# A change to a kernel

A Trainium2 kernel in Tile for eight cores. Each change is traced through the code before it is run; then its result is given, and at the end why.

## The reference

~~~python
import jax, jax.numpy as jnp
from jax import lax
import numpy as np
D_MODEL = 2048
BATCH = 1
SEQ = 256
DEPTH = 1
CHUNK = 64
D_HGRN = D_MODEL // 2
HGRN_HEAD_DIM = 128
HGRN_HEADS = D_HGRN // HGRN_HEAD_DIM
D_POOL = D_MODEL - D_HGRN
POOL_WINDOWS = (2, 4, 8, 16)
N_POOL_GROUPS = len(POOL_WINDOWS)
POOL_GROUP_DIM = D_POOL // N_POOL_GROUPS
D_IN = 4 * D_HGRN + D_POOL
D_FF = 5632
RMS_EPS = 1e-6
kernel_name = "hymba_style_hgrn2_pool_macaron_block"
def rmsnorm(x, gain):
    x32 = x.astype(jnp.float32)
    y = x32 * lax.rsqrt(jnp.mean(x32 * x32, axis=-1, keepdims=True) + RMS_EPS)
    return (y * gain.astype(jnp.float32)).astype(x.dtype)
def swiglu(h, w_gate, w_up, w_down):
    return (jax.nn.silu(h @ w_gate) * (h @ w_up)) @ w_down
def hgrn2_mixer(q, f_logit, i, g, lb, g_norm):
    b_sz, t_len, _ = q.shape
    n_chunks = t_len // CHUNK
    f = lb.astype(jnp.float32) + (1.0 - lb.astype(jnp.float32)) * jax.nn.sigmoid(f_logit.astype(jnp.float32))
    log_f = jnp.log(f)
    k = 1.0 - f
    def to_chunks(a):
        a = a.astype(jnp.float32).reshape(b_sz, n_chunks, CHUNK, HGRN_HEADS, HGRN_HEAD_DIM)
        return a.transpose(1, 0, 3, 2, 4)
    qs, ks, vs, gs = to_chunks(q), to_chunks(k), to_chunks(i), to_chunks(log_f)
    causal = jnp.tril(jnp.ones((CHUNK, CHUNK), dtype=bool))
    def step(state, xs):
        qc, kc, vc, gc = xs
        cum = jnp.cumsum(gc, axis=2)
        diff = cum[:, :, :, None, :] - cum[:, :, None, :, :]
        decay = jnp.exp(jnp.where(causal[None, None, :, :, None], diff, -jnp.inf))
        scores = jnp.einsum('bhtd,bhsd,bhtsd->bhts', qc, kc, decay)
        o_intra = jnp.einsum('bhts,bhsv->bhtv', scores, vc)
        o_inter = jnp.einsum('bhtk,bhkv->bhtv', qc * jnp.exp(cum), state)
        last = cum[:, :, -1:, :]
        new_state = jnp.exp(last[:, :, 0, :])[..., None] * state + jnp.einsum(
            'bhsk,bhsv->bhkv', kc * jnp.exp(last - cum), vc)
        return new_state, o_intra + o_inter
    state0 = jnp.zeros((b_sz, HGRN_HEADS, HGRN_HEAD_DIM, HGRN_HEAD_DIM), jnp.float32)
    _, o = lax.scan(step, state0, (qs, ks, vs, gs))
    o = o.transpose(1, 0, 3, 2, 4).reshape(b_sz, t_len, HGRN_HEADS, HGRN_HEAD_DIM)
    o = rmsnorm(o, g_norm).reshape(b_sz, t_len, D_HGRN)
    return (o * jax.nn.silu(g.astype(jnp.float32))).astype(q.dtype)
def pool_mixer(u, w_pool, pool_scale):
    t_len = u.shape[1]
    u32 = u.astype(jnp.float32)
    pos = jnp.arange(t_len, dtype=jnp.int32)
    outs = []
    for gi, w in enumerate(POOL_WINDOWS):
        seg = u32[..., gi * POOL_GROUP_DIM:(gi + 1) * POOL_GROUP_DIM]
        csum = jnp.cumsum(seg, axis=1)
        csum_prev = jnp.pad(csum, ((0, 0), (w, 0), (0, 0)))[:, :t_len]
        count = jnp.minimum(pos + 1, w).astype(jnp.float32)[None, :, None]
        pooled = (csum - csum_prev) / count - seg
        outs.append(jnp.einsum('btc,cd->btd', pooled, w_pool[gi].astype(jnp.float32)))
    y = jnp.concatenate(outs, axis=-1) * pool_scale.astype(jnp.float32)
    return y.astype(u.dtype)
def setup_float32(seed: int = 0) -> dict:
    key = jax.random.key(0)
    ks = jax.random.split(key, 20)
    n = jax.random.normal
    def gain(k, d):
        return 1.0 + 0.02 * n(k, (DEPTH, d), jnp.float32)
    return {
        "x": n(ks[0], (BATCH, SEQ, D_MODEL), jnp.float32),
        "ffn1_pre_g": gain(ks[1], D_MODEL),
        "ffn1_w_gate": n(ks[2], (DEPTH, D_MODEL, D_FF), jnp.float32) * D_MODEL ** -0.5,
        "ffn1_w_up": n(ks[3], (DEPTH, D_MODEL, D_FF), jnp.float32) * D_MODEL ** -0.5,
        "ffn1_w_down": n(ks[4], (DEPTH, D_FF, D_MODEL), jnp.float32) * D_FF ** -0.5,
        "ffn1_post_g": gain(ks[5], D_MODEL),
        "mix_pre_g": gain(ks[6], D_MODEL),
        "w_in": n(ks[7], (DEPTH, D_MODEL, D_IN), jnp.float32) * D_MODEL ** -0.5,
        "hgrn_lb_logits": n(ks[8], (DEPTH + 1, D_HGRN), jnp.float32),
        "hgrn_g_norm": gain(ks[9], HGRN_HEAD_DIM),
        "w_pool": n(ks[10], (DEPTH, N_POOL_GROUPS, POOL_GROUP_DIM, POOL_GROUP_DIM), jnp.float32) * POOL_GROUP_DIM ** -0.5,
        "pool_scale": gain(ks[11], D_POOL),
        "w_out": n(ks[12], (DEPTH, D_MODEL, D_MODEL), jnp.float32) * D_MODEL ** -0.5,
        "mix_post_g": gain(ks[13], D_MODEL),
        "ffn2_pre_g": gain(ks[14], D_MODEL),
        "ffn2_w_gate": n(ks[15], (DEPTH, D_MODEL, D_FF), jnp.float32) * D_MODEL ** -0.5,
        "ffn2_w_up": n(ks[16], (DEPTH, D_MODEL, D_FF), jnp.float32) * D_MODEL ** -0.5,
        "ffn2_w_down": n(ks[17], (DEPTH, D_FF, D_MODEL), jnp.float32) * D_FF ** -0.5,
        "ffn2_post_g": gain(ks[18], D_MODEL),
    }
def reference_float32(x, ffn1_pre_g, ffn1_w_gate, ffn1_w_up, ffn1_w_down, ffn1_post_g,
              mix_pre_g, w_in, hgrn_lb_logits, hgrn_g_norm, w_pool, pool_scale,
              w_out, mix_post_g, ffn2_pre_g, ffn2_w_gate, ffn2_w_up, ffn2_w_down,
              ffn2_post_g):
    lb_all = jnp.cumsum(jax.nn.softmax(hgrn_lb_logits.astype(jnp.float32), axis=0), axis=0)
    split_at = [D_HGRN, 2 * D_HGRN, 3 * D_HGRN, 4 * D_HGRN]
    for l in range(DEPTH):
        h = swiglu(rmsnorm(x, ffn1_pre_g[l]), ffn1_w_gate[l], ffn1_w_up[l], ffn1_w_down[l])
        x = x + 0.5 * rmsnorm(h, ffn1_post_g[l])
        h = rmsnorm(x, mix_pre_g[l])
        proj = h @ w_in[l]
        q, f_logit, i, g, u = jnp.split(proj, split_at, axis=-1)
        y_rec = hgrn2_mixer(q, f_logit, i, g, lb_all[l], hgrn_g_norm[l])
        y_pool = pool_mixer(u, w_pool[l], pool_scale[l])
        y = jnp.concatenate([y_rec, y_pool], axis=-1) @ w_out[l]
        x = x + rmsnorm(y, mix_post_g[l])
        h = swiglu(rmsnorm(x, ffn2_pre_g[l]), ffn2_w_gate[l], ffn2_w_up[l], ffn2_w_down[l])
        x = x + 0.5 * rmsnorm(h, ffn2_post_g[l])
    return x
_drawn_inputs = setup_float32
def setup_float32(seed=0):
    import zlib
    import numpy as np
    out = dict(_drawn_inputs(seed))
    spreads = {}
    factors = {'ffn1_pre_g': 3.28,
     'ffn1_post_g': 4.731,
     'hgrn_g_norm': 24.148,
     'pool_scale': 18.369,
     'mix_post_g': 10.977,
     'ffn2_pre_g': 18.521,
     'ffn2_post_g': 35.168}
    for name, (base, spread) in spreads.items():
        noise = np.random.default_rng([zlib.crc32(name.encode()), seed]).standard_normal(out[name].shape)
        drawn = base * np.exp(spread * noise) if base else spread * noise
        out[name] = __import__('jax').numpy.asarray(drawn.astype(out[name].dtype))
    for name, factor in factors.items():
        out[name] = (out[name] * factor).astype(out[name].dtype)
    return out
def setup_inputs():
    return {k: jnp.asarray(v).astype(jnp.bfloat16) for k, v in setup_float32(0).items()}
def reference(**inputs):
    out = reference_float32(**{k: v.astype(jnp.float32) for k, v in inputs.items()})
    return jax.tree.map(lambda v: v.astype(jnp.bfloat16), out)
~~~

## The kernel

This version passes the check below. Parts that the changes do not touch are left out, as marked.

~~~python
import numpy as np
import ml_dtypes
from contextlib import ExitStack
import concourse.tile as tile
import concourse.bass as bass
from concourse import mybir
BF = mybir.dt.bfloat16
F32 = mybir.dt.float32
ALU = mybir.AluOpType
ACT = mybir.ActivationFunctionType
ENG = mybir.EngineType
GROUPS = [list(range(8))]
EPS = 1e-6
POOL_W = (2, 4, 8, 16)
def input_shard_spec():
    ax = ("core_a", "core_b", "hbm")
    return {
        "ffn1_w_gate": (None, None, ax),
        "ffn1_w_up": (None, None, ax),
# ... lines 20 to 26 stand in the diff
    }
def _consts():
    n = 128
    u = np.arange(n)[:, None]
    t = np.arange(n)[None, :]
    cols = [np.eye(n)]
    sel = np.zeros((128, 128), np.float32)
    for p in range(128):
        sel[p // 16, p] = 1.0
    cols.append(sel)
    for lv in range(7):
        m = 1 << lv
        same = (u // (2 * m)) == (t // (2 * m))
        cols.append(same & ((u % (2 * m)) < m) & ((t % (2 * m)) >= m))
    cols.append(u == t)
    cst = np.concatenate([np.asarray(c, np.float32) for c in cols], axis=1).astype(ml_dtypes.bfloat16)
    ones = (u % 16 == t % 16).astype(np.float32) / 2048.0
    pt = np.zeros((8, n, 3 * n), np.float32)
    for core in range(8):
        w = POOL_W[core // 2]
        ss = np.arange(2 * n)[:, None]
        tt = np.arange(2 * n)[None, :]
        p = ((ss <= tt) & (ss > tt - w)) / np.minimum(tt + 1, w) - (ss == tt)
# ... lines 50 to 55 left out
class Sched:
    def __init__(self):
        self.free = dict(T=0.0, V=0.0, A=0.0, G=0.0, N=0.0)
        self.now = 0.0
# ... lines 60 to 63 left out
    def spawn(self, gen, prio, at=0.0):
        self.n += 1
        th = [gen, prio, self.n, None, at]
        self.step(th, None)
# ... lines 68 to 81 left out
    def set(self, key, t):
        self.flags[key] = t
        for th in self.parked.pop(key, ()):
            th[3], th[4] = "N", max(self.now, t)
            self.q.append(th)
    def run(self):
        while self.q:
            best = min(self.q, key=lambda th: (max(th[4], self.free[th[3]]), th[1], th[2]))
            self.q.remove(best)
            self.now = max(self.now, best[4], self.free[best[3]])
            self.cur = best[1]
            if best[3] == "T":
                gap = self.now - self.free["T"]
                if gap > 0.6:
                    self.filler(int(0.6 * gap / 0.27))
            self.step(best, self.now)
        assert not self.parked, list(self.parked)
def kernel(tc, ins, outs):
# ... lines 100 to 105 left out
    V, A, G, T, D = nc.vector, nc.scalar, nc.gpsimd, nc.tensor, nc.sync
    with ExitStack() as es:
        wp = es.enter_context(tc.tile_pool(name="w", bufs=1))
        sp = es.enter_context(tc.tile_pool(name="s", bufs=1))
        tp = es.enter_context(tc.tile_pool(name="t", bufs=2))
        px = tc.tile_pool(name="x", bufs=1)
        xp = px.__enter__()
        pp = es.enter_context(tc.tile_pool(name="ps", bufs=8, space=bass.MemoryType.PSUM))
        def bank(shape, dt=F32):
            return pp.tile(shape, dt, name="bank", tag="bank")
        gu = wp.tile([128, 16, 1408], BF, name="gu")
        wd = wp.tile([128, 6, 2048], BF, name="wd")
        win = wp.tile([128, 16, 768], BF, name="win")
        wo = wp.tile([128, 2, 2048], BF, name="wo")
        xb = [xp.tile([128, 2048], BF, name=f"xb{h}") for h in range(2)]
        cst = sp.tile([128, C_N], BF, name="cst")
# ... lines 122 to 131 stand in the diff
        paced = []
        def load(o, i, depth=None):
            ins_ = D.dma_start(out=o, in_=i)
            if depth and len(paced) >= depth:
                tc.add_manual_dep(
                    ins_.ins,
                    paced[-depth].ins.name,
                    mybir.DependencyInfo(mybir.DependencyClass.Sync, mybir.DependencyReason.DATA),
                    reason="pace",
                )
            paced.append(ins_)
        def load_gu(n, k0, k1, depth=None):
            for k in range(k0, k1):
# ... lines 145 to 156 stand in the diff
            for k in range(0, 16, 4):
                load(win[:, k : k + 4, o : o + n], wv[:, k : k + 4, bass.ds(c0, n)], depth)
        def load_wo(depth):
            for c in range(2):
                for j in range(2):
                    load(wo[:, j, c * 1024 : (c + 1) * 1024], ins["w_out"][0][bass.ds(pid * 128 + j * 1024, 128), c * 1024 : (c + 1) * 1024], depth)
        A.dma_start(out=cst[:, 0:256], in_=cst_d[:, 0:256])
        A.dma_start(out=gp16[:], in_=ins["ffn1_pre_g"][0].rearrange("(k p) -> k p", p=128))
        for c in range(2):
            load(xb[0][:, c * 1024 : (c + 1) * 1024], ins["x"][0, 0:128, c * 1024 : (c + 1) * 1024])
        load_gu(1, 0, 4)
        load(xb[1][:], ins["x"][0, 128:256])
        load_gu(1, 4, 9)
        pid = D.partition_id()
        grp = nc.s_assert_within(pid >> 1, 0, 3)
        load_gu(1, 9, 10)
        load(ones[:], ones_d[:, :])
        load_gu(1, 10, 11)
        for h in range(2):
# ... lines 176 to 182 stand in the diff
        load_gu(1, 15, 16)
        wd1 = ins["ffn1_w_down"][0]
        for k in range(6):
            p = 128 if k < 5 else 64
            load(wd[0:p, k], wd1[k * 128 : k * 128 + p], 4)
            if k == 1:
                load(lbl[:], ins["hgrn_lb_logits"][:, :])
                load(psc[:], ins["pool_scale"][:, :])
            if k == 3:
                load(gnb[:], ins["hgrn_g_norm"][:].partition_broadcast(128))
        load_win(4, 0)
        load_win(4, 1)
        load_win(4, 2)
# ... lines 196 to 219 stand in the diff
        xres = [xsb[:, 0], xsb[:, 1]]
        xg = [None, None]
        gx = [None, None]
        mix = {}
        S = Sched()
        LAT = 0.2
        def op(eng, ready, dur, fn):
            now = yield (eng, ready)
            fn()
            S.free[eng] = now + dur
            return now + dur + LAT
        def mm(n):
            return n / 1950.0
        def v1(n):
            return 0.075 + n * 1.04e-3
        def v2(n):
            return 0.075 + n * 0.52e-3
        def ac(n):
            return 0.09 + n * 0.83e-3
        def gp(n):
            return 0.12 + n * 2.0e-3
        def either(ready, n, fv, fa):
            if max(S.free["A"], ready) <= max(S.free["V"], ready):
                t = yield from op("A", ready, ac(n), fa)
            else:
                t = yield from op("V", ready, v1(n), fv)
            return t
        def copy_any(ready, n, o, i):
            t = yield from either(ready, n, lambda: V.tensor_copy(o, i), lambda: A.copy(o, i))
            return t
        def rms_pow(ready, ms_ap, scale, eps, r, n=1):
            v = tp.tile([128, n], F32, name=f"rv{n}")
            t = yield from op(
                "V", ready, v1(n), lambda: V.tensor_scalar(out=v[:], in0=ms_ap, scalar1=scale, scalar2=eps, op0=ALU.mult, op1=ALU.add)
            )
            m = mhalf[:] if n == 1 else mhalf[:].to_broadcast([128, n])
            t = yield from op("G", t, 0.45 + 2e-3 * n, lambda: G.tensor_tensor(out=r, in0=v[:], in1=m, op=ALU.pow))
            return t
# ... lines 258 to 260 left out
        def x_quad(h, q, ready):
            box = {}
            def f():
                box["ps"] = bank([128, 4, 128], BF)
                for j in range(4):
                    kt = q * 4 + j
                    T.transpose(box["ps"][:, j], xb[h][:, kt * 128 : (kt + 1) * 128], ident)
            t = yield from op("T", ready, 4 * mm(128), f)
            def fv():
                V.tensor_tensor(
                    out=xT1[h][:, q * 4 : q * 4 + 4],
                    in0=box["ps"][:],
                    in1=gT[:, q * 4 : q * 4 + 4].unsqueeze(2).to_broadcast([128, 4, 128]),
                    op=ALU.mult,
                )
            def fa():
                for j in range(4):
                    kt = q * 4 + j
                    A.activation(xT1[h][:, kt], box["ps"][:, j], ACT.Copy, scale=gT[:, kt : kt + 1])
            S.spawn(x_evac(h, q, t, fv, fa), h - 4)
        def x_evac(h, q, t, fv, fa):
            if q % 2 == 0:
                t = yield from op("V", t, v1(512), fv)
            else:
# ... lines 285 to 291 stand in the diff
            t = yield from rms_pow(t, ss[:], 1.0 / 2048, EPS, r[:])
            S.set(("r", 0, h), t)
            mix["r", 0, h] = r[:]
        CW = (256, 256, 192)
        def ffn(st, h, lhs, k_major):
            banks = [None] * 3
            def gmm(k, c):
                if banks[c] is None:
                    banks[c] = bank([128, 512])
                w = CW[c]
# ... lines 302 to 308 left out
            hT = tp.tile([128, 6, 128], BF, name="hT")
# ... lines 310 to 315 left out
                if k_major:
                    order = [(k, c) for k in range(16) for c in range(3)]
            seen = set()
            for k, c in order:
                if st == 0 and c == 0 and k % 4 == 0:
                    yield ("flag", ("xT", h, k // 4))
                t = yield from op("T", arr["gu", st, k], mm(2 * CW[c]), lambda: gmm(k, c))
# ... lines 323 to 328 stand in the diff
                if k == 0:
                    boxes[c]["b"] = bank([128, 512])
                T.matmul(boxes[c]["b"][:], lhsT=hT[:, k], rhs=wd[:, k, c * 512 : (c + 1) * 512], start=k == 0, stop=k == 5)
            order = [(c, k) for c in range(4) for k in range(6)]
            if (st, h) == (0, 0):
                order = [(c, k) for k in range(6) for c in range(4)]
            if h == 1:
                order = [(c, k) for k0, k1 in ((0, 4), (4, 6)) for c in (0, 1) for k in range(k0, k1)] + order[12:]
# ... lines 337 to 346 stand in the diff
            else:
                t = yield from copy_any(t, 512, y[:, c * 512 : (c + 1) * 512], b[:])
            S.set(("y", st, h, c), t)
        def h_chunk(st, h, c, b, hT, t):
            w, o = CW[c], c * 256
            sg = tp.tile([128, 256], BF, name="sg")
            yield ("flag", ("r", st, h))
            r = mix["r", st, h]
            t = yield from op("A", max(t, S.now), ac(w), lambda: A.activation(sg[:, 0:w], b[:, 0:w], ACT.Silu, scale=r))
            t = yield from op(
                "V",
                t,
                v1(w) + 0.06,
                lambda: V.scalar_tensor_tensor(
                    out=hh[h][:, o : o + w], in0=b[:, w : 2 * w], scalar=r, in1=sg[:, 0:w], op0=ALU.mult, op1=ALU.mult
# ... lines 362 to 374 stand in the diff
                yield from op("A", S.now + 2.0, 1.3, lambda: A.activation(dz[:], eps4[:], ACT.Sqrt))
        def c_send(st, h, y):
            total = 0
            for c in range(4):
                yield ("flag", ("y", st, h, c))
                if c == 0:
                    continue
                b0 = 0 if c == 1 else 2 * c
                piece = a2a[h][b0 * 16 : (c + 1) * 32]
                src = y[:, b0 * 256 : (c + 1) * 512].rearrange("p (b c) -> p b c", c=256)
                def f():
                    return cc.remote_dma_broadcast_einops(
                        piece, src, remote_sem=semof["a", st, h], rearrange="R (S p) b c -> S (b p) R c"
                    )
                incs = []
                t = yield from op("G", S.now, 0.3, lambda: incs.append(f()))
                total += incs[0]
            cc.wait_inc(semof["a", st, h], total, acquire=[a2a[h][:]])
            S.spawn(chain(st, h, S.now + (2.1 if st else 2.6)), h - 6)
        def c_gather(st, h, o, i, t, pat="R p f -> S p R f", **kw):
            def f():
                inc = cc.remote_dma_broadcast_einops(o, i, remote_sem=semof["g", st, h], repeat=pat, **kw)
                cc.wait_inc(semof["g", st, h], inc, acquire=[o])
# ... lines 398 to 404 stand in the diff
                for i in range(8):
                    T.matmul(box["s"][:], lhsT=ident, rhs=a[:, i], start=i == 0, stop=i == 7)
            t3 = yield from op("T", t, 8 * mm(256), fs)
            s3 = box["s"]
            junk = tp.tile([128, 256], BF, name="jk")
            s4 = stt4[h][:, st % 2]
            t = yield from op("A", t3, ac(256) + 0.1, lambda: A.activation(junk[:], s3[:], ACT.Square, accum_out=s4[:, 0:1]))
            yield ("flag", "setup1")
            S.spawn(chain_side(st, h, s3, t3, box, s4), h - 6)
            def f():
# ... lines 415 to 444 stand in the diff
            if st == 0:
                yield ("flag", ("side", st, h))
            w = sp.tile([128, 3], F32, name=f"w{h}")
            def fw():
                m = box["mp"]
                V.tensor_scalar(out=w[:, 0:1], in0=m[:, 1:2], scalar1=r[:], scalar2=m[:, 0:1], op0=ALU.mult, op1=ALU.add)
                V.tensor_scalar(out=w[:, 1:2], in0=w[:, 0:1], scalar1=r[:], scalar2=m[:, 2:3], op0=ALU.mult, op1=ALU.add)
            r1 = sp.tile([128, 1], F32, name=f"rx{st}{h}")
            v = tp.tile([128, 1], F32, name="rv1")
            tr = max(t, S.now)
            def fr1():
                t = yield from op("V", max(tr, S.now), 0.33, fw)
                t = yield from op(
# ... lines 458 to 460 left out
                    lambda: V.tensor_scalar(out=v[:], in0=w[:, 1:2], scalar1=0.0, scalar2=EPS, op0=ALU.max, op1=ALU.add),
                )
                tg = yield from op("G", t, 0.5, lambda: G.tensor_tensor(out=r1[:], in0=v[:], in1=mhalf[:], op=ALU.pow))
                return t, tg, r1
            if st == 0:
                t, tg, _ = yield from fr1()
            xn = tp.tile([128, 256], BF, name="xn")
            xp_ = tp.tile([128, 256], F32, name="xpre") if st == 0 else xn
            yield ("flag", ("xg", st, h))
            yield ("flag", ("yg2", st, h))
            t = yield from op(
                "V",
                max((t if st == 0 else tr) - LAT, S.now),
                v1(256),
                lambda: V.scalar_tensor_tensor(out=xp_[:], in0=box["yg2"][:], scalar=r[:], in1=xg[h][:], op0=ALU.mult, op1=ALU.add),
            )
            if st == 0:
                t = yield from op(
                    "V", tg, 0.2, lambda: V.tensor_scalar(out=xn[:], in0=xp_[:], scalar1=r1[:], scalar2=None, op0=ALU.mult)
                )
            else:
                S.spawn(chain_r1(st, h, fr1), h - 5)
            def ft():
                box["ps"] = bank([128, 2, 128], BF)
                for ct in range(2):
                    T.transpose(box["ps"][:, ct], xn[:, ct * 128 : (ct + 1) * 128], ident)
            t = yield from op("T", t, 2 * mm(128), ft)
            m = tp.tile([128, 16, 2, 8], BF, name="m")
            t = yield from op(
                "V",
                t,
                0.2,
                lambda: V.tensor_copy(m[:].rearrange("p t c b -> p c b t"), box["ps"][:].rearrange("p c (b t) -> p c b t", b=8)),
            )
            t = yield from c_gather(st, h, ag[h][:], m[:].rearrange("p t c b -> p (t c b)"), t)
            S.set(("ag", st, h), t)
            t = S.now + 0.5
# ... lines 498 to 503 stand in the diff
            def f():
                inc = cc.remote_dma_broadcast_einops(
                    rtok[h][:], r1[:], remote_sem=semof["r", h], repeat="R (b t) c -> S (R t) b c", sizes=dict(b=8)
                )
                cc.wait_inc(semof["r", h], inc, acquire=[rtok[h][:]])
            t = yield from op("G", t, 0.3, f)
            mix["r", 2, h] = rtok[h][:, 0]
            S.set(("r", 2, h), t + 3.0)
# ... lines 512 to 520 stand in the diff
            S.spawn(chain_yg2(st, h, yg, yg2, t), h - 6)
            ta = yield from op("A", t, ac(256) + 0.1, lambda: A.activation(junk[:], yg[:], ACT.Square, accum_out=s4[:, 2:3]))
            yield ("flag", ("xg", st, h))
            tv = yield from op(
                "V",
                t - LAT,
                v1(256) + 0.1,
                lambda: V.scalar_tensor_tensor(
                    out=junk2[:], in0=s3[:], scalar=2.0, in1=gx[h][:], op0=ALU.mult, op1=ALU.mult, accum_out=s4[:, 1:2]
                ),
            )
            yield ("flag", ("xg", st, h))
            def f():
                box["mp"] = bank([128, 3])
                T.matmul(box["mp"][:], lhsT=ones[:], rhs=s4[:, 1:4], start=True, stop=True)
            tm = yield from op("T", max(ta, tv), 0.1, f)
            S.set(("side", st, h), tm)
        def chain_yg2(st, h, yg, yg2, t):
            t = yield from op("G", t, gp(256), lambda: G.tensor_tensor(out=yg2[:], in0=yg[:], in1=gall[:, 2 * st + 1], op=ALU.mult))
            S.set(("yg2", st, h), t)
        def make_xg(st, h, x, t):
            w = sp.tile([128, 256], F32, name=f"xg{h}")
            junk = tp.tile([128, 256], BF, name="jk3")
            yield from op(
                "A", t, ac(256) + 0.1, lambda: A.activation(junk[:], x, ACT.Square, accum_out=stt4[h][:, st % 2, 3:4])
            )
            t = yield from op("G", t, gp(256), lambda: G.tensor_tensor(out=w[:], in0=x, in1=gall[:, 2 * st + 1], op=ALU.mult))
            xg[h] = w
            w2 = sp.tile([128, 256], F32, name=f"gx{h}")
            t = yield from op("G", t, gp(256), lambda: G.tensor_tensor(out=w2[:], in0=x, in1=gall[:, 2 * st], op=ALU.mult))
            gx[h] = w2
            S.set(("xg", st, h), t)
        def lhs_ag(h):
            def f(k):
                b, ct = k // 2, k % 2
                return ag[h][:].rearrange("p r (t j) -> p (r t) j", j=16)[:, :, ct * 8 + b]
            return f
        def setup0():
            V.memset(warm[:], 0.0)
            A.activation(hh[0][:, 0:8], warm[:, 0:8], ACT.Silu)
            V.memset(mhalf[:], -0.5)
            V.memset(eps4[:], 4.0 * EPS)
            wb = bank([128, 512])
            for _ in range(5):
                T.matmul(wb[:], lhsT=warm[:, 0:128], rhs=warm[:], start=True, stop=True)
# ... lines 566 to 578 stand in the diff
                    T.matmul(
                        box["b"][:], lhsT=cst[0:8, C_SEL : C_SEL + 128], rhs=g5[:, i0:i1].rearrange("p a b -> p (a b)"), start=True, stop=True
                    )
                t1 = yield from op("T", t, mm(512), f)
                yield from copy_any(t1, 512, gall[:, i0:i1].rearrange("p a b -> p (a b)"), box["b"][:])
            t1 = S.now
            for h in range(2):
                S.spawn(make_xg(0, h, xsb[:, h], t1), 3)
            S.set("setup1", S.now + 1)
        def setup2(t):
            box = {}
            def f():
                box["l"] = bank([128, 2], BF)
                T.transpose(box["l"][:], lbl[:], ident[0:2, 0:2])
                box["p"] = bank([128, 1])
# ... lines 594 to 601 left out
            def f1():
                V.tensor_copy(l[:], box["l"][:])
                V.tensor_copy(pscT[:], box["p"][:])
                V.tensor_tensor(out=d[:], in0=l[:, 0:1], in1=l[:, 1:2], op=ALU.subtract)
            t = yield from op("V", t, 0.4, f1)
            t = yield from op("A", t, 0.2, lambda: A.activation(d[:], d[:], ACT.Tanh, scale=0.5))
            def f2():
                V.tensor_scalar(out=B[:], in0=d[:], scalar1=-0.25, scalar2=0.25, op0=ALU.mult, op1=ALU.add)
                V.tensor_scalar(out=Ac[:], in0=d[:], scalar1=0.25, scalar2=0.75, op0=ALU.mult, op1=ALU.add)
                V.tensor_scalar(out=nB[:], in0=d[:], scalar1=0.25, scalar2=-0.25, op0=ALU.mult, op1=ALU.add)
# ... lines 612 to 618 left out
        def mt(shape, dt, name):
            return mix["pool"].tile(shape, dt, name=name)
# ... lines 621 to 634 left out
        def m_prod(h, fb, t):
# ... lines 636 to 655 left out
            for lv in range(7):
# ... lines 657 to 662 left out
                kl, _ = sides(kT[:])
                _, qr = sides(qT[:])
                xkl, _ = sides(xk[h][:, lv])
                _, xqr = sides(xq[h][:, lv])
# ... lines 667 to 677 left out
                t = yield from op("V", t - LAT, v1(128), lambda: V.tensor_tensor(out=xq[h][:, 7], in0=P[:], in1=qT[:], op=ALU.mult))
# ... lines 679 to 681 left out
        def m_state(h, t):
            kl = mt([128, 128], BF, "kl")
            t = yield from op("G", t, 0.38, lambda: G.tensor_tensor(out=kl[:], in0=mix["Sx", h][:], in1=mix["kT", h][:], op=ALU.mult))
# ... lines 685 to 692 left out
            def f2():
                box["c"] = bank([128, 128])
                T.matmul(box["c"][:], lhsT=klt[:], rhs=mix["v", h][:], start=True, stop=True)
            t = yield from op("T", t, mm(128), f2)
            stt = sp.tile([128, 128], BF, name="state")
# ... lines 698 to 708 left out
            t1 = yield from op("G", max(t1, arr["gnb"]), gp(128), lambda: G.tensor_tensor(out=gs[:], in0=gs[:], in1=gnb[:], op=ALU.mult))
# ... lines 710 to 714 left out
        def m_pool(h, b, t):
# ... lines 716 to 722 left out
            def f1():
                box["p"] = bank([128, 2, 128])
                for c in range(2):
                    T.matmul(box["p"][:, c], lhsT=u[:, c * 128 : (c + 1) * 128], rhs=ptm[:, h], start=True, stop=h == 0)
                    if h == 1:
                        T.matmul(box["p"][:, c], lhsT=mix["u", 0][:, c * 128 : (c + 1) * 128], rhs=ptm[:, 2], start=False, stop=True)
# ... lines 729 to 731 left out
            def f2():
                box["y"] = bank([128, 128])
                for c in range(2):
                    T.matmul(box["y"][:], lhsT=wpl[:, c], rhs=pl[:, c], start=c == 0, stop=c == 1)
# ... lines 736 to 739 left out
        def mixer(h):
# ... lines 741 to 796 left out
            junk = mt([128, 128], BF, "jo")
            sso = mt([128, 1], F32, "sso")
            t = yield from op("A", t, ac(128) + 0.1, lambda: A.activation(junk[:], ob[:], ACT.Square, accum_out=sso[:]))
            ro = sp.tile([128, 1], F32, name=f"ro{h}")
            t = yield from rms_pow(t, sso[:], 1.0 / 128, EPS, ro[:])
            yr = mt([128, 128], BF, "yr")
            yield ("flag", ("gs", h))
            t = yield from op(
                "V",
                t,
                v1(128),
                lambda: V.scalar_tensor_tensor(out=yr[:], in0=ob[:], scalar=ro[:], in1=mix["gs", h][:], op0=ALU.mult, op1=ALU.mult),
            )
            def ft():
                box["t"] = bank([128, 128], BF)
                T.transpose(box["t"][:], yr[:], ident)
            t = yield from op("T", t, mm(128), ft)
            t = yield from op("V", t, v1(128), lambda: V.tensor_copy(oT[:, 0], box["t"][:]))
            yield ("flag", ("pool", h))
            t = max(t, S.now)
            y = tp.tile([128, 2048], BF, name="ysb")
            for c in range(4):
                def fw(j):
                    if j == 1:
                        box["w"] = bank([128, 512])
                    T.matmul(box["w"][:], lhsT=oT[:, j], rhs=wo[:, j, c * 512 : (c + 1) * 512], start=j == 1, stop=j == 0)
                for j in (1, 0):
                    t1 = yield from op("T", max(t, arr["wo"]), mm(512), lambda: fw(j))
                S.spawn(evac(1, h, c, y, box["w"], t1), h - 4)
            yield from c_send(1, h, y)
        def late_loads():
            yield ("flag", ("gu done", 0, 1))
            load_gu(2, 0, 16, 4)
            px.__exit__(None, None, None)
# ... lines 831 to 853 stand in the diff
        arr["wo"] = 60.0
        with tc.manual_schedule(engines={ENG.PE, ENG.DVE, ENG.Activation, ENG.Pool, ENG.SP}):
            setup0()
            S.free["T"] = 2.6
            S.filler = filler
            S.spawn(x_prep(0, (2.8, 3.6)), 0)
            S.spawn(x_prep(1, (9.7, 9.7)), 1)
            S.spawn(x_stats(0, 6.5), 2)
            S.spawn(x_stats(1, 11.5), 2)
            S.spawn(setup1(30.0), 1)
# ... lines 864 to 869 stand in the diff
~~~

## The check

Each version is built for the chip and then run in the instruction-level simulator with its race detector on. The run must end, and the outputs must be finite and agree with the reference within bounds. A version can fail by a data race, a semaphore race, a deadlock, NaN or inf, wrong values, a read of memory that it has not written, or a refusal by the build. The simulator fills memory that was never written with NaN and refuses most reads of bytes that still belong to an earlier tile. Tile gives a tile its slot at its first write; tiles of one tag take their slots in the order in which the code first writes them, while other ready work may be reordered; a deadlock over slots is found when the kernel is built. The race detector takes semaphore waits and drains, with what follows from them, as order. Queue order serves between TensorE's matmuls and transposes, except in the row-tile case below; on another engine it does not order a compute instruction's write after an earlier compute instruction's read, whatever the distance. It also counts as data races, when nothing orders them, two engines on one PSUM bank and 32-partition quadrant, reads included; two matmuls from different row tiles of one tiling mode into one bank and quadrant; and two Pool instructions in which different Q7 cores both read or both write the same 16 partitions, the cores being counted from each operand's start partition. A wait on an engine's compute instruction covers its earlier compute instructions. Most reads of SBUF or PSUM bytes last written under another tensor's name are refused, padding included.

## Change 1, to the kernel above

~~~diff
--- before.py
+++ after.py
@@ -20,7 +20,7 @@
         "ffn1_w_down": (None, ax, None),
         "ffn2_w_gate": (None, None, ax),
         "ffn2_w_up": (None, None, ax),
-        "ffn2_w_down": (None, ax, None),
+        "ffn2_w_down": (None, None, ax),
         "w_pool": (None, ("core_a", "core_b"), None, "hbm"),
         "pool_scale": (None, ax),
         "hgrn_lb_logits": (None, ax),
@@ -122,10 +122,11 @@
         ident = cst[:, 0:128]
         gp16 = sp.tile([16, 128], BF, name="gp16")
         ones = sp.tile([128, 128], F32, name="ones")
-        g5 = sp.tile([8, 5, 256], BF, name="g5")
+        g5 = sp.tile([8, 4, 256], BF, name="g5")
         xsb = sp.tile([128, 2, 256], BF, name="xsb")
         lbl = sp.tile([2, 128], BF, name="lbl")
         gnb = sp.tile([128, 128], BF, name="gnb")
+        gp2 = sp.tile([128, 256], BF, name="gp2")
         psc = sp.tile([1, 128], BF, name="psc")
         ptm = sp.tile([128, 3, 128], BF, name="ptm")
         wpl = sp.tile([128, 2, 128], BF, name="wpl")
@@ -145,12 +146,14 @@
                 for j, w in enumerate(("gate", "up")):
                     src = ins[f"ffn{n}_w_{w}"][0].rearrange("(k p) f -> p k f", p=128)
                     load(gu[:, k, j * 704 : (j + 1) * 704], src[:, k], depth)
-        def load_wd(n, depth=None):
-            src = ins[f"ffn{n}_w_down"][0]
-            for c in range(2):
-                for k in range(6):
-                    p = 128 if k < 5 else 64
-                    load(wd[0:p, k, c * 1024 : (c + 1) * 1024], src[k * 128 : k * 128 + p, c * 1024 : (c + 1) * 1024], depth)
+        wd2 = win[:].rearrange("p k f -> p (k f)").rearrange("p (r f) -> p r f", r=8)
+        def load_wd2(depth=None):
+            src = ins["ffn2_w_down"][0].rearrange("(r q) f -> r q f", r=8)
+            for c in range(3):
+                p = 96 if c == 2 else 128
+                sc = src[:, 256 * c : 256 * c + 2 * p].rearrange("r (p k) f -> p r (k f)", k=2)
+                for r in range(0, 8, 2):
+                    load(wd2[0:p, r : r + 2, c * 512 : (c + 1) * 512], sc[:, r : r + 2], depth)
         wv = ins["w_in"][0].rearrange("(k p) c -> p k c", p=128)
         def load_win(depth, i):
             o, n, c0 = ((0, 128, pid * 128 + 1024), (128, 128, pid * 128), (256, 128, pid * 128 + 2048), (384, 128, pid * 128 + 3072), (512, 256, grp * 256 + 4096))[i]
@@ -176,7 +179,7 @@
             xv = ins["x"][0][bass.ds(pid * 16 + h * 128, 16), :].rearrange("t (b c) -> b t c", b=8)
             load(xsb[:, h], xv)
             load_gu(1, 11 + h, 12 + h)
-        for i, nm in enumerate(("ffn1_post_g", "mix_pre_g", "mix_post_g", "ffn2_pre_g", "ffn2_post_g")):
+        for i, nm in enumerate(("ffn1_post_g", "mix_pre_g", "mix_post_g", "ffn2_pre_g")):
             load(g5[:, i], ins[nm][0].rearrange("(b c) -> b c", b=8))
             if i % 2:
                 load_gu(1, 13 + i // 2, 14 + i // 2)
@@ -196,24 +199,29 @@
         load_win(4, 3)
         load(cst[:, 256:], cst_d[:, 256:])
         load_win(4, 4)
+        load(gp2[:], ins["ffn2_post_g"][0][bass.ds(pid * 256, 256)].partition_broadcast(128))
         load(ptm[:].rearrange("p a b -> p (a b)"), pt_d[:, :, :].rearrange("g p c -> (g p) c")[bass.ds(pid * 128, 128), :])
         load(wpl[:], ins["w_pool"][0, 0].rearrange("(j p) d -> p j d", p=128))
         load_wo(4)
         a2a = [sp.tile([128, 8, 256], BF, name=f"a2a{h}") for h in range(2)]
         ag = [sp.tile([128, 8, 256], BF, name=f"ag{h}") for h in range(2)]
         rtok = [sp.tile([128, 8, 1], F32, name=f"rtok{h}") for h in range(2)]
+        sst = [sp.tile([128, 8, 1], F32, name=f"sst{h}") for h in range(2)]
+        x2f = a2a
+        hag = [[wd[:, h * 3 + c].rearrange("p (r f) -> p r f", r=8) for c in range(3)] for h in range(2)]
         cc = es.enter_context(
-            tc.collective(replica_groups=GROUPS, shared_outs=[t[:] for t in a2a + ag + rtok], sems=14)
+            tc.collective(replica_groups=GROUPS, shared_outs=[t[:] for t in a2a + ag + rtok + sst + [wd]], sems=20)
         )
-        keys = [(kind, st, h) for st in range(3) for h in range(2) for kind in ("a", "g")]
-        semof = dict(zip(keys + [("r", 0), ("r", 1)], cc.sems))
+        keys = [(kind, st, h) for st in range(2) for h in range(2) for kind in ("a", "g")]
+        keys += [(kind, h) for kind in ("r", "x", "h0", "h1", "h2", "y") for h in range(2)]
+        semof = dict(zip(keys, cc.sems))
         eps4 = sp.tile([128, 1], F32, name="eps4")
         mhalf = sp.tile([128, 1], F32, name="mhalf")
-        gall = sp.tile([128, 5, 256], BF, name="gall")
+        gall = sp.tile([128, 4, 256], BF, name="gall")
         gT = sp.tile([128, 16], F32, name="gT")
         xT1 = [xp.tile([128, 16, 128], BF, name=f"xT1_{h}") for h in range(2)]
-        xk = [sp.tile([128, 7, 128], BF, name=f"xk{h}") for h in range(2)]
-        xq = [sp.tile([128, 8, 128], BF, name=f"xq{h}") for h in range(2)]
+        xk = [sp.tile([128, 7, 128], BF, name="xk")] * 2
+        xq = [sp.tile([128, 8, 128], BF, name="xq")] * 2
         hh = [sp.tile([128, 768], BF, name=f"hh{h}") for h in range(2)]
         stt4 = [sp.tile([128, 2, 4], F32, name=f"stt4{h}") for h in range(2)]
         warm = sp.tile([128, 512], BF, name="warm")
@@ -285,7 +293,7 @@
                 t = yield from op("A", t, 4 * ac(128), fa)
             S.set(("xT", h, q), t)
         def x_stats(h, ready):
-            junk = xp.tile([128, 2048], BF, name="junk")
+            junk = tp.tile([128, 2048], BF, name="ysb")
             ss = sp.tile([128, 1], F32, name=f"ss0{h}")
             t = yield from op("A", ready, ac(2048), lambda: A.activation(junk[:], xb[h][:], ACT.Square, accum_out=ss[:]))
             r = sp.tile([128, 1], F32, name=f"r0{h}")
@@ -323,6 +331,9 @@
                 if k == 15:
                     S.spawn(h_chunk(st, h, c, banks[c], hT, t), h - 4)
             S.set(("gu done", st, h), t)
+            if st == 2:
+                yield from down2(h)
+                return
             y = tp.tile([128, 2048], BF, name="ysb")
             boxes = [{} for _ in range(4)]
             def dmm(c, k):
@@ -337,10 +348,79 @@
             for c, k in order:
                 if c < 2 and k % 2 == 0:
                     yield ("flag", ("hT", st, h, k // 2))
-                t = yield from op("T", arr["wd", st, k if st == 0 else c // 2], mm(512), lambda: dmm(c, k))
+                t = yield from op("T", arr["wd", st, k], mm(512), lambda: dmm(c, k))
                 if k == 5:
                     S.spawn(evac(st, h, c, y, boxes[c]["b"], t), h - 4)
             yield from c_send(st, h, y)
+        def down2(h):
+            box = {}
+            def dmm(c, r):
+                if c == 0 and r == 0:
+                    box["b"] = bank([128, 256])
+                p = CW[c] // 2
+                for j in range(2):
+                    T.matmul(
+                        box["b"][:],
+                        lhsT=hag[h][c][0:p, r, j * 128 : (j + 1) * 128],
+                        rhs=wd2[0:p, r, c * 512 + j * 256 : c * 512 + (j + 1) * 256],
+                        start=c == 0 and r == 0 and j == 0,
+                        stop=c == 2 and r == 7 and j == 1,
+                    )
+            for c in range(3):
+                yield ("flag", ("hT", 2, h, c))
+                for r in range(8):
+                    t = yield from op("T", arr["wd", 2, c], 2 * mm(256), lambda: dmm(c, r))
+            S.spawn(final(h, box["b"], t), h - 6)
+        def final(h, b, t):
+            ss = sp.tile([128, 1], F32, name=f"ssy{h}")
+            yg = sp.tile([128, 256], BF, name=f"ygb{h}")
+            junk = tp.tile([128, 256], BF, name="jk")
+            tv = yield from op("V", t, v1(256), lambda: V.tensor_tensor(out=yg[:], in0=b[:], in1=gp2[:], op=ALU.mult))
+            ta = yield from op("A", t, ac(256) + 0.1, lambda: A.activation(junk[:], b[:], ACT.Square, accum_out=ss[:]))
+            incs = []
+            def f1():
+                incs.append(cc.remote_dma_broadcast_einops(ag[h][:], yg[:], remote_sem=semof["y", h], repeat="R p f -> S p R f"))
+            def f2():
+                incs.append(cc.remote_dma_broadcast_einops(sst[h][:], ss[:], remote_sem=semof["y", h], repeat="R p f -> S p R f"))
+                cc.wait_inc(semof["y", h], sum(incs), acquire=[ag[h][:], sst[h][:]])
+            yield from op("G", tv, 0.3, f1)
+            t = yield from op("G", ta, 0.3, f2)
+            t = t + 2.3
+            s1 = sp.tile([128, 1], F32, name=f"s1{h}")
+            rr = sp.tile([128, 1], F32, name=f"rr{h}")
+            t = yield from op(
+                "V", t, 0.1, lambda: V.tensor_reduce(out=s1[:], in_=sst[h][:, :, 0], axis=mybir.AxisListType.X, op=ALU.add)
+            )
+            if h == 1:
+                rt = sp.tile([128, 1], F32, name="rt")
+                t = yield from op("A", t, 0.1, lambda: A.activation(rt[:], s1[:], ACT.Sqrt, scale=4.0 / 2048, bias=eps4[:]))
+                t = yield from op("V", t, 0.08, lambda: V.reciprocal(rr[:], rt[:]))
+            else:
+                t = yield from rms_pow(t, s1[:], 4.0 / 2048, 4.0 * EPS, rr[:])
+            yf = ag[h][:].rearrange("p r c -> p (r c)")
+            xf = x2f[h][:].rearrange("p r c -> p (r c)")
+            xo = tp.tile([128, 2048], BF, name="ysb")
+            ys = tp.tile([128, 2048], BF, name="ysb") if h else None
+            rows = slice(h * 128, (h + 1) * 128)
+            def stt(e, lo, hi):
+                e.scalar_tensor_tensor(out=xo[:, lo:hi], in0=yf[:, lo:hi], scalar=rr[:], in1=xf[:, lo:hi], op0=ALU.mult, op1=ALU.add)
+            def put(lo, hi):
+                D.dma_start(out=out[0, rows, lo:hi], in_=xo[:, lo:hi])
+            if h == 0:
+                for lo in range(0, 2048, 512):
+                    yield from op("V", t, v1(512), lambda: stt(V, lo, lo + 512))
+                    yield from op("N", S.now, 0, lambda: None)
+                put(0, 2048)
+                return
+            c1, c2, c3 = 768, 1280, 2048
+            yield from op("V", t, v1(c1), lambda: stt(V, 0, c1))
+            put(0, c1)
+            for lo, hi in ((c1, c2), (c2, c3)):
+                ta = yield from op("A", t, ac(hi - lo), lambda: A.activation(ys[:, lo:hi], yf[:, lo:hi], ACT.Copy, scale=rr[:]))
+                yield from op(
+                    "V", ta, v2(hi - lo), lambda: V.tensor_tensor(out=xo[:, lo:hi], in0=ys[:, lo:hi], in1=xf[:, lo:hi], op=ALU.add)
+                )
+                put(lo, hi)
         def evac(st, h, c, y, b, t):
             if c == 3:
                 t = yield from op("A", t, ac(512), lambda: A.copy(y[:, 1536:2048], b[:]))
@@ -362,13 +442,29 @@
                 ),
             )
             box = {}
+            p = w // 2 if st == 2 else 128
             def f():
                 box["ps"] = bank([128, 2, 128], BF)
                 for j in range(2):
-                    k = c * 2 + j
-                    T.transpose(box["ps"][:, j], hh[h][:, k * 128 : (k + 1) * 128], ident)
+                    cols = hh[h][:, o + j : o + w : 2] if st == 2 else hh[h][:, o + j * 128 : o + (j + 1) * 128]
+                    T.transpose(box["ps"][0:p, j], cols, ident)
             t = yield from op("T", t, 2 * mm(128), f)
-            t = yield from copy_any(t, 256, hT[:, c * 2 : c * 2 + 2], box["ps"][:])
+            if st == 2:
+                hs = sp.tile([128, 2, 128], BF, name=f"hs{h}{c}")
+                t = yield from copy_any(t, 256, hs[0:p], box["ps"][0:p])
+                def fsend():
+                    sem = semof[f"h{c}", h]
+                    dst = hag[h][c][0:p]
+                    inc = cc.remote_dma_broadcast_einops(
+                        dst, hs[0:p].rearrange("p a b -> p (a b)"), remote_sem=sem, repeat="R p f -> S p R f"
+                    )
+                    cc.wait_inc(sem, inc, acquire=[dst])
+                t = yield from op("G", t, 0.3, fsend)
+                t += 2.6
+                if c == 2:
+                    yield from op("G", t - 2.6, 0.3, mix["x2", h])
+            else:
+                t = yield from copy_any(t, 256, hT[:, c * 2 : c * 2 + 2], box["ps"][:])
             S.set(("hT", st, h, c), t)
             if (st, h, c) == (2, 1, 2):
                 dz = sp.tile([128, 1], F32, name="dz")
@@ -398,7 +494,7 @@
             t = yield from op("G", t, 0.1, f)
             return t + 2.6
         def chain(st, h, t):
-            a, last, half = a2a[h], st == 2, st != 1
+            a, half = a2a[h], st != 1
             box = {}
             def fs():
                 box["s"] = bank([128, 256])
@@ -415,30 +511,10 @@
                 box["b"] = bank([128, 1])
                 T.matmul(box["b"][:], lhsT=ones[:], rhs=s4[:, 0:1], start=True, stop=True)
             t = yield from op("T", t, 0.1, f)
-            if last:
-                rt = sp.tile([128, 1], F32, name=f"rt{h}")
-                x3 = sp.tile([128, 256], BF, name=f"x2_{h}")
-                if h == 1:
-                    t = yield from op("A", t, 0.1, lambda: A.activation(rt[:], box["b"][:], ACT.Sqrt, scale=4.0, bias=eps4[:]))
-                    rr = sp.tile([128, 1], F32, name="rti")
-                    t = yield from op("V", t, 0.08, lambda: V.reciprocal(rr[:], rt[:]))
-                else:
-                    rr = sp.tile([128, 1], F32, name=f"ry{st}{h}")
-                    t = yield from rms_pow(t, box["b"][:], 4.0, 4.0 * EPS, rr[:])
-                yield ("flag", ("side", st, h))
-                t = yield from op(
-                    "V",
-                    max(t, S.now),
-                    v1(256),
-                    lambda: V.scalar_tensor_tensor(out=x3[:], in0=box["yg"][:], scalar=rr[:], in1=xres[h], op0=ALU.mult, op1=ALU.add),
-                )
-                t = yield from c_gather(st, h, ag[h][:], x3[:], t, "R (b t) c -> S (R t) b c", sizes=dict(b=8))
-                S.set(("out", h), t)
-                return
             k = 4.0 if half else 1.0
             r = sp.tile([128, 1], F32, name=f"ry{st}{h}")
             t = yield from rms_pow(t, box["b"][:], k, k * EPS, r[:])
-            x1 = sp.tile([128, 256], F32, name=f"x{st}_{h}")
+            x1 = sp.tile([128, 256], BF if st else F32, name=f"x{st}_{h}")
             def fx():
                 V.scalar_tensor_tensor(out=x1[:], in0=box["yg"][:], scalar=r[:], in1=xres[h], op0=ALU.mult, op1=ALU.add)
                 xres[h] = x1[:]
@@ -498,6 +574,13 @@
             t = yield from op("V", t, v1(256), fx)
             if st == 0:
                 yield from make_xg(1, h, x1[:], t)
+            else:
+                def fs2():
+                    inc = cc.remote_dma_broadcast_einops(
+                        x2f[h][:], x1[:], remote_sem=semof["x", h], repeat="R (b t) c -> S (R t) b c", sizes=dict(b=8)
+                    )
+                    cc.wait_inc(semof["x", h], inc, acquire=[x2f[h][:]])
+                mix["x2", h] = fs2
         def chain_r1(st, h, fr1):
             yield ("flag", ("side", st, h))
             _, t, r1 = yield from fr1()
@@ -512,9 +595,6 @@
         def chain_side(st, h, s3, t, box, s4):
             box["yg"] = yg = tp.tile([128, 256], F32, name="yg")
             t = yield from op("V", t, v1(256), lambda: V.tensor_tensor(out=yg[:], in0=s3[:], in1=gall[:, 2 * st], op=ALU.mult))
-            if st == 2:
-                S.set(("side", st, h), t)
-                return
             junk = tp.tile([128, 256], BF, name="jk")
             junk2 = tp.tile([128, 256], BF, name="jk2")
             box["yg2"] = yg2 = tp.tile([128, 256], F32, name="yg2")
@@ -566,13 +646,13 @@
             G.memset(wd[64:128, 5, :], 0.0)
             for h in range(2):
                 G.memset(hh[h][:, 704:768], 0.0)
-                G.memset(xk[h][:], 0.0)
-                G.memset(xq[h][:], 0.0)
+            G.memset(xk[0][:], 0.0)
+            G.memset(xq[0][:], 0.0)
             gps = bank([128, 16], BF)
             T.transpose(gps[:], gp16[:], ident[0:16, 0:16])
             V.tensor_copy(gT[:], gps[:])
         def setup1(t):
-            for i0, i1 in ((0, 2), (2, 4), (4, 5)):
+            for i0, i1 in ((0, 2), (2, 4)):
                 box = {}
                 def f():
                     box["b"] = bank([128, (i1 - i0) * 256])
@@ -831,23 +911,20 @@
             mix["pool"] = es.enter_context(tc.tile_pool(name="m", bufs=2, reuse_waits="tile"))
             S.set("mpool", S.now)
             yield ("flag", ("y", 0, 1, 3))
-            load_wd(2, 3)
+            load_wd2(3)
         def half_thread(h):
             yield from ffn(0, h, lambda k: xT1[h][:, k], h == 0)
             S.spawn(mixer(h), h - 2)
             yield ("flag", ("ag", 1, h))
             yield from ffn(2, h, lhs_ag(h), h == 0)
-        def store(h):
-            yield ("flag", ("out", h))
-            D.dma_start(out=out[0, h * 128 : (h + 1) * 128], in_=ag[h][:].rearrange("p r c -> p (r c)"))
         arr = {}
         for k in range(16):
             arr["gu", 0, k] = 4.75 + 1.092 * k + (1.6 if k >= 4 else 0) + (0.8 if k >= 10 else 0)
             arr["gu", 2, k] = 62.5 + 1.4 * k
         for k in range(6):
             arr["wd", 0, k] = 23.6 + 1.59 * (k + 1)
-        for c in range(2):
-            arr["wd", 2, c] = 90.0 + 5.0 * c
+        for c in range(3):
+            arr["wd", 2, c] = 87.0 + 4.5 * c
         for o, t in ((0, 37.2), (128, 41.5), (256, 45.5), (384, 50.0), (512, 55.0)):
             arr["win", o] = t
         arr["gnb"] = 40.0
@@ -864,6 +941,5 @@
             S.spawn(setup2(33.0), 3)
             for h in range(2):
                 S.spawn(half_thread(h), h)
-                S.spawn(store(h), 3)
             S.spawn(late_loads(), 2)
             S.run()
~~~

### Trace

1. Hunks in order.
 a. `"ffn2_w_down": (None, None, ax)`: the shard becomes [5632, 256].
 b. `g5` shrinks from 5 to 4 rows; `gp2` [128,256] is new.
 c. `load_wd` is replaced by `wd2`, a view of `win` as [128,8,1536], and `load_wd2`.
 d. The gain loop loses `ffn2_post_g`; a `gp2` load is added.
 e. `sst`, `x2f = a2a` and `hag` (views of `wd`) are added; the semaphores go to 20; `gall` shrinks to 4; `xk` and `xq` become one tile each for both halves.
 f. `x_stats` moves its junk to tag `ysb`.
 g. `ffn` at st 2 goes to `down2`, then `final`.
 h. `h_chunk` at st 2 transposes strided columns and broadcasts `hs` into `hag`.
 i. `chain` loses its last branch; `x1` at st 1 is BF and is broadcast as `x2`.
 j. The memsets cover one `xk` and one `xq`; `late_loads` calls `load_wd2(3)`; `store` goes.

2. Shapes of `load_wd2`. The source rows are r*704+q. For c=0 and c=1, p=128 and rows 256c to 256c+255 are taken. For c=2, p=96 and rows 512 to 703 are taken. Row 256c+2p+k goes to partition p, column c*512+k*256. `win` holds 16*768 = 12288 = 8*1536 elements, and 3*512 = 1536. The view is exact, and (k f) is contiguous in a row-major [5632,256] shard.

3. Does the transposed side pair with it? `hh[h][:, o + j : o + w : 2]` gives columns 256c+j+2p, so row p of slot j matches k=j. For c=2, the slice 513:704:2 has 96 columns, equal to `p = w // 2`. The output `box["ps"][0:p, j]` is [96,128], in 96 partitions starting at 0. `down2` contracts `lhsT=hag[h][c][0:p, r, ...]` with `wd2[0:p, r, ...]`: K=128 or 96, M=128, N=256, 48 matmuls in one group, start at (0,0,0) and stop at (2,7,1). The pairing holds.

4. Semaphores: st 0 and 1, two halves and two kinds give 8 keys; six kinds times two halves give 12. The total is 20, equal to `sems=20`. Each of "x", "h0", "h1" and "h2" has one send and one wait per half. "y" has two sends and one wait on `sum(incs)`, after both. No key is missing, as `c_send`, `c_gather` and `chain` now run for st 0 and 1 only.

5. Removed waits: `store` waited on `("out", h)`, set only in the removed branch; both go. `("side", 2, h)` had its setter and waiter in removed code. `("hT", 2, h, c)` is still set and is awaited in `down2`. No thread stays parked through these.

6. `final`: ss sums squares of 256 columns per core, and `sst[:, :, 0]` adds eight cores. The scale 4/2048 with 4*EPS gives half of the normalised value. `gp2` takes columns pid*256 of the gain. `gall[:, 2 * st + 1]` reaches index 3 at st 1, within 4. V and A both read bank `b`; Tile orders such a same-bank pair.

7. Space: `xk`, `xq`, `g5`, `gall`, `x1` and `x2_` give back more than `gp2`, `hs`, `ygb` and `sst` take (about 6.9 KB against 4.7 KB), and the `xp` junk goes too. No growth.

8. Who else uses the bytes that `load_wd2` writes? Before, the second down weights went into `wd`, whose stage-0 readers are the `dmm` matmuls of ffn(0,0) and ffn(0,1). The guard `yield ("flag", ("y", 0, 1, 3))` fitted that, since evac(0,1,3) follows the last such matmul. Now the target is `win`, loaded by `load_win` with the `w_in` columns, and `arr["win", o]` at 37.2 to 55.0 times its use by the mixer's projections. The projection lines themselves are left out. Is every reader of `win` emitted before the flag?

9. Emission order, traced. evac(0,1,3) runs `S.set(("y", 0, 1, 3), t)`. `late_loads` is parked on that key; it wakes on "N" at t and issues all 12 loads at once, without a yield. On the other path, `c_send(0, 1, y)` wakes on the same flag, sends its last piece with a "G" op, and only then spawns `chain(0, 1)` at `S.now + 2.6`. That chain runs its `s`, `b` and `r` ops, the flags, the transpose and `c_gather` into `ag[1]`, and then sets `("ag", 0, 1)`. Tokens 128 to 255 reach `mixer(1)` only through `ag[1]`, so its projections cannot be emitted before that. They are therefore emitted after the DMA writes to `win`, by a wide margin of operations.

10. What do the semaphores then enforce? Tile tracks dependencies per instruction in the order in which the code writes them. The 12 DMAs wait for readers of `win` already emitted. The projections of `mixer(1)` come later in that order, so they wait for the DMAs and read the new bytes. `win[:, k, o:o+n]` at k=0 is flat bytes 0 to 767 elements, which lie in wd2 row r=0, c=0 and half of c=1; at k=15 it is 11520 to 12287, in r=7. All 12288 elements of partitions 0 to 95 are replaced; in partitions 96 to 127 the c=2 parts keep `w_in`. `mixer(1)` multiplies by rows of `ffn2_w_down` instead of `w_in`. Projections of `mixer(0)` emitted after the flag suffer alike.

11. How does this show? `wd2` is a view of tile `win`, so there is no foreign name. All bytes were written, and Tile's semaphores order every access, so there is no race. The DMAs depend on earlier readers and on the pacing of `load_gu(2)`, whose buffers stage 0 frees; no cycle appears. The gates stay finite (f lies between lb and 1). q, f, i, g and u of the second half are unrelated to the reference, and `mix_post_g` at about 11 carries that mixer output into x.

12. Shared `xk` and `xq`: could `m_prod(1)` be emitted before the score matmuls of half 0? The lines of `mixer` that read them are left out, so this stays open; it too would be wrong values. The zero halves are the same for both halves.

13. Remote writes into `wd`, `a2a` and `ag` carry `acquire=` on their waits; the Trainium skill does not say how the collective gates its peers, but nothing printed shows a failure.

14. Weighing: step 9 holds on every schedule the code can produce, because the chain to `mixer(1)` starts from the very flag that releases the loads. The forecast is a run that ends with finite, wrong outputs in rows 128 to 255. The open point of step 12 would end the same way.

Verdict before the run: it gives wrong values (chance of passing: 5 in 100).

### Result

The version gave wrong values.

~~~text
AssertionError: relative error 1.352363e+00 > 2e-2
assert 1.3523634491798886 < 0.02
~~~

## Trying a fix

Steps 9 and 10 found it: `("y", 0, 1, 3)` lets `load_wd2(3)` overwrite `win` before `mixer(1)` is emitted, hence 1.352363 against 2e-2. The repair must issue the loads after both mixers and keep `down2` behind them; `("y", 1, h, 3)` follows every projection.

~~~diff
--- before.py
+++ after.py
@@ -368,4 +368,5 @@
                     )
             for c in range(3):
+                yield ("flag", "wd2")
                 yield ("flag", ("hT", 2, h, c))
                 for r in range(8):
@@ -911,6 +912,8 @@
             mix["pool"] = es.enter_context(tc.tile_pool(name="m", bufs=2, reuse_waits="tile"))
             S.set("mpool", S.now)
-            yield ("flag", ("y", 0, 1, 3))
+            yield ("flag", ("y", 1, 0, 3))
+            yield ("flag", ("y", 1, 1, 3))
             load_wd2(3)
+            S.set("wd2", S.now)
         def half_thread(h):
             yield from ffn(0, h, lambda k: xT1[h][:, k], h == 0)
~~~

Both halves' last output projections now precede the 12 loads, so the projections likely read `w_in`, and flag `wd2` keeps the second down matmuls after the loads. Neither mixer waits for `down2`, so no cycle is expected. No space or semaphore count changes. What remains is the shared `xk` and `xq`, whose readers are partly left out, and the new remote buffers, which the first fault may have hidden. Chance of passing: 84 in 100.

The patched version passed the check.

The run confirms that later emission cures the fault, the change kept whole (not run on a chip). Flags order only the emission; the DMAs' waits still come from readers of `win`. "after both mixers" is too strong: the last reads of `win` suffice. "follows every projection" is a guess at left-out lines, though `mixer` awaits `("gs", h)` and `("pool", h)` first. The `wd2` flag was not tested alone, so its need is unproven.

## Why change 1 failed

Tile takes its waits from the order in which the code writes accesses; that comes from the Tile model, as the message names only the error. In the kernel before the change, the flag guarded loads into `wd`, whose last stage-0 matmul precedes it, and `win` was not reloaded. The built program itself asks for the wrong rows, so a chip would be expected to read them too (not run on a chip).

The trace in hindsight. Steps 8 to 10 decided it, and they hold: new target, old flag, loads emitted too early. The 12 loads, 20 semaphores, 48 matmuls and 12288 elements recount correctly, as do 6912 bytes saved against 4672 added in step 7.

Step 9 rests partly on left-out lines: the projections and the wait of `mixer` are not printed, only the chain that feeds it. Whether `mixer(0)` suffered as well stays open, since the patched version waits for both halves. Which output rows differed is not shown either.

The doubt of step 12, shared `xk` and `xq`, and that of step 13, remote writes into `wd`, stand unchanged in the patched version, so the simulator's check finds no fault there; that says nothing of a chip.

To carry over. When a late load is moved into another live buffer, recheck the flag that releases it: it must follow the emission of the last read of what the new target held before, and the reads of the loaded data must be emitted after the load, because Tile orders accesses as the code writes them and a too early load gives ordered but wrong data.
